# A change to a kernel

A Trainium2 kernel in Tile for eight cores. Each change is traced through the code before it is run; then its result is given, and at the end why.

## The inputs

From the reference program:

~~~python
D_MODEL = 1024
BATCH = 1
SEQ = 1024
DEPTH = 1
SB_HEADS = 8
SB_HEAD_DIM = 64
SB_WIDTH = SB_HEADS * SB_HEAD_DIM
Q_BLOCK = 128
ML_HEADS = 4
ML_HEAD_DIM = 128
ML_WIDTH = ML_HEADS * ML_HEAD_DIM
ML_CHUNK = 64
CONV_WIDTH = 4
N_BRANCH = 2
SPLIT_SIZES = (SB_WIDTH, SB_WIDTH, SB_WIDTH, SB_WIDTH,
               ML_WIDTH, ML_WIDTH, ML_WIDTH, ML_WIDTH, ML_WIDTH,
               ML_HEADS, ML_HEADS, D_MODEL, D_MODEL)
IN_COLS = 4 * SB_WIDTH + 5 * ML_WIDTH + 2 * ML_HEADS + N_BRANCH * D_MODEL
F_GATE_OFFSET = 4 * SB_WIDTH + 5 * ML_WIDTH + ML_HEADS
DEEPNORM_ALPHA = (2.0 * DEPTH) ** 0.25
DEEPNORM_BETA = (8.0 * DEPTH) ** -0.25
LN_EPS = 1e-5
kernel_name = "hybrid_stickbreak_mlstm_deepnorm_adaln"
_drawn_inputs = setup_float32
def setup_float32(seed: int = 0) -> dict:
    key = jax.random.key(0)
    ks = jax.random.split(key, 14)
    D = D_MODEL
    nrm = lambda k, shape: jax.random.normal(k, shape, jnp.float32)
    x = nrm(ks[0], (BATCH, SEQ, D))
    c = nrm(ks[1], (BATCH, D))
    w_ada = nrm(ks[2], (DEPTH, D, 3 * D)) * (0.1 * D ** -0.5)
    b_ada = 0.01 * nrm(ks[3], (DEPTH, 3 * D))
    w_in = nrm(ks[4], (DEPTH, D, IN_COLS)) * D ** -0.5
    b_in = 0.02 * nrm(ks[5], (DEPTH, IN_COLS))
    b_in = b_in.at[:, F_GATE_OFFSET:F_GATE_OFFSET + ML_HEADS].add(
        jnp.linspace(3.0, 6.0, ML_HEADS, dtype=jnp.float32))
    conv_w = nrm(ks[6], (DEPTH, CONV_WIDTH, 2 * ML_WIDTH)) * CONV_WIDTH ** -0.5
    conv_b = 0.02 * nrm(ks[7], (DEPTH, 2 * ML_WIDTH))
    ml_norm_g = 1.0 + 0.02 * nrm(ks[8], (DEPTH, ML_WIDTH))
    w_sb_proj = nrm(ks[9], (DEPTH, SB_WIDTH, D)) * (SB_WIDTH ** -0.5 * DEEPNORM_BETA)
    w_ml_proj = nrm(ks[10], (DEPTH, ML_WIDTH, D)) * (ML_WIDTH ** -0.5 * DEEPNORM_BETA)
    w_out = nrm(ks[11], (DEPTH, D, D)) * (D ** -0.5 * DEEPNORM_BETA)
    ln_g = 1.0 + 0.02 * nrm(ks[12], (DEPTH, D))
    ln_b = 0.02 * nrm(ks[13], (DEPTH, D))
    return {"x": x, "c": c, "w_ada": w_ada, "b_ada": b_ada, "w_in": w_in, "b_in": b_in,
            "conv_w": conv_w, "conv_b": conv_b, "ml_norm_g": ml_norm_g,
            "w_sb_proj": w_sb_proj, "w_ml_proj": w_ml_proj, "w_out": w_out,
            "ln_g": ln_g, "ln_b": ln_b}
def setup_float32(seed=0):
    import zlib
    import numpy as np
    out = dict(_drawn_inputs(seed))
    spreads = {}
    factors = {'b_ada': 8.0, 'conv_b': 8.0, 'ml_norm_g': 8.0, 'ln_g': 2.89, 'ln_b': 2.747}
    for name, (base, spread) in spreads.items():
        noise = np.random.default_rng([zlib.crc32(name.encode()), seed]).standard_normal(out[name].shape)
        drawn = base * np.exp(spread * noise) if base else spread * noise
        out[name] = __import__('jax').numpy.asarray(drawn.astype(out[name].dtype))
    for name, factor in factors.items():
        out[name] = (out[name] * factor).astype(out[name].dtype)
    return out
def setup_inputs():
    return {k: jnp.asarray(v).astype(jnp.bfloat16) for k, v in setup_float32(0).items()}
~~~

## The kernel

This version passes the check below.

~~~python
import concourse.bass as bass
from concourse import mybir
from concourse import libnrt
from concourse.replica_groups import get_dma_mask_from_physical, logical_to_physical_core_id
BF = mybir.dt.bfloat16
F32 = mybir.dt.float32
AF = mybir.ActivationFunctionType
OP = mybir.AluOpType
ALL8 = ("core_a", "core_b", "hbm")
G8 = [list(range(8))]
ALPHA = 2.0 ** 0.25
ALPHA_HI = 1.1875
EPS = 1e-5
QK_SCALE = 128.0 ** -0.5 / 4.0
def input_shard_spec():
    return {
        "w_ada": (None, None, ALL8),
        "b_ada": (None, ALL8),
    }
def kernel(tc, ins, outs):
    nc = tc.nc
    x, c, w_ada, b_ada, w_in, b_in = (ins[k] for k in ("x", "c", "w_ada", "b_ada", "w_in", "b_in"))
    conv_w, conv_b, ml_g = ins["conv_w"], ins["conv_b"], ins["ml_norm_g"]
    w_sb, w_ml, w_out, ln_g, ln_b = (ins[k] for k in ("w_sb_proj", "w_ml_proj", "w_out", "ln_g", "ln_b"))
    out = outs[0]
    NOSYNC = mybir.DependencyInfo(mybir.DependencyClass.NoSync, mybir.DependencyReason.DATA)
    SYNC = mybir.DependencyInfo(mybir.DependencyClass.Sync, mybir.DependencyReason.DATA)
    with (
        tc.sbuf_pool(name="sb", bufs=1) as sb,
        tc.sbuf_pool(name="rot", bufs=2) as rot,
        tc.sbuf_pool(name="rot4", bufs=4) as rot4,
        tc.psum_pool(name="psc", bufs=3) as psc,
        tc.psum_pool(name="pmm", bufs=3) as pmm,
        tc.psum_pool(name="pacc", bufs=2) as pacc,
    ):
        V, S, P, T, Q = nc.vector, nc.scalar, nc.gpsimd, nc.tensor, nc.sync
        def sc_(shape=(128, 512), dt=F32):
            return psc.tile(list(shape), dt, name="sc")
        def mm(shape=(128, 512), dt=F32):
            return pmm.tile(list(shape), dt, name="mm")
        def acc(shape=(128, 512), dt=F32):
            return pacc.tile(list(shape), dt, name="acc")
        def rsqrt_newton(v, eps, shape):
            I32 = mybir.dt.int32
            y = rot.tile(shape, F32, name="nwy")
            a = rot.tile(shape, F32, name="nwa")
            V.tensor_scalar(v, v, eps, None, OP.add)
            V.tensor_scalar(y[:].bitcast(I32), v.bitcast(I32), 1, None, OP.arith_shift_right)
            V.tensor_scalar(y[:].bitcast(I32), y[:].bitcast(I32), -1.0, 1597463007.0, OP.mult, OP.add)
            for it in range(3):
                V.tensor_tensor(a[:], y[:], y[:], OP.mult)
                V.scalar_tensor_tensor(a[:], a[:], -0.5, v, OP.mult, OP.mult)
                V.scalar_tensor_tensor(v if it == 2 else y[:], a[:], 1.5, y[:], OP.add, OP.mult)
        ccol = sb.tile([128, 8], BF, name="ccol")
        Q.dma_start(out=ccol[:], in_=c[0].rearrange("(p k) -> p k", k=8))
        ada = sb.tile([128, 8, 384], BF, name="ada", tag="ada")
        Q.dma_start(out=ada[:], in_=w_ada[0].rearrange("(p k) n -> p k n", k=8))
        bada = sb.tile([128, 3], BF, name="bada")
        Q.dma_start(out=bada[:], in_=b_ada[0].rearrange("(i p) -> p i", p=128))
        xs = sb.tile([128, 8, 1024], BF, name="xs")
        xv = x[0].rearrange("(t p) d -> p t d", p=128)
        xld = []
        def xload(lo, hi):
            xld.append(Q.dma_start(out=xs[:, :, 128 * lo:128 * hi], in_=xv[:, :, 128 * lo:128 * hi]))
        xload(0, 2)
        pidq = Q.partition_id()
        pidv = V.partition_id()
        pidt = T.partition_id()
        hq = pidq // 2
        wv_in = w_in[0].rearrange("(k p) n -> p k n", p=128)
        wqk = sb.tile([128, 8, 128], BF, name="wqk", tag="wqk")
        wzv = sb.tile([128, 8, 128], BF, name="wzv")
        wtm = sb.tile([128, 8, 130], BF, name="wtm")
        wmk = sb.tile([128, 8, 128], BF, name="wmk", tag="wmk")
        wmq = sb.tile([128, 8, 128], BF, name="wmq", tag="wmq")
        wmo = sb.tile([128, 8, 128], BF, name="wmo", tag="wmo")
        wmz = sb.tile([128, 8, 128], BF, name="wmz", tag="wmz")
        wgs = sb.tile([128, 8, 128], BF, name="wgs")
        wgm = sb.tile([128, 8, 128], BF, name="wgm")
        def wload(dst, off, n):
            Q.dma_start(out=dst, in_=wv_in[:, :, bass.ds(off, n)])
        wload(wqk[:, :, 0:64], pidq * 64, 64)
        wload(wqk[:, :, 64:128], pidq * 64 + 512, 64)
        xload(2, 4)
        xload(4, 6)
        xload(6, 8)
        NA, NBB = 9, 13
        NB = NA + NBB
        browa = sb.tile([NA, 128], BF, name="browa")
        V.memset(browa[:], 0.0)
        browb = sb.tile([NBB, 128], BF, name="browb")
        bi = b_in[0]
        sbb = bi[0:2048].rearrange("(r n) -> r n", r=4)[:, bass.ds(pidq * 64, 64)]
        Q.dma_start(out=browa[0:1, 0:128].rearrange("o (r n) -> o r n", r=2), in_=sbb[0:2, :].unsqueeze(0))
        Q.dma_start(out=browa[2:7, :], in_=bi[2048:4608].rearrange("(r n) -> r n", r=5)[:, bass.ds(hq * 128, 128)])
        Q.dma_start(out=browa[7:9, 0:1], in_=bi[4608:4616].rearrange("(r h) -> r h", r=2)[:, bass.ds(hq, 1)])
        Q.dma_start(out=browa[1:2, 0:64], in_=sbb[3:4, :])
        Q.dma_start(out=browa[1:2, 64:128], in_=sbb[2:3, :])
        wload(wtm[:, :, 0:128], hq * 128 + 3072, 128)
        wload(wtm[:, :, 128:129], hq + 4608, 1)
        wload(wtm[:, :, 129:130], hq + 4612, 1)
        wload(wmk[:], hq * 128 + 2560, 128)
        wload(wzv[:, :, 0:64], pidq * 64 + 1536, 64)
        wload(wzv[:, :, 64:128], pidq * 64 + 1024, 64)
        Q.dma_start(out=browb[0:2, :], in_=bi[4616:6664].rearrange("(r n) -> r n", r=2)[:, bass.ds(pidq * 128, 128)])
        Q.dma_start(out=browb[2:4, :], in_=conv_b[0].rearrange("(r n) -> r n", r=2)[:, bass.ds(hq * 128, 128)])
        for r in range(2):
            Q.dma_start(out=browb[4 + 4 * r:8 + 4 * r, :], in_=conv_w[0][:, bass.ds(hq * 128 + 512 * r, 128)])
        Q.dma_start(out=browb[12:13, :], in_=ml_g[0][bass.ds(hq * 128, 128)].unsqueeze(0))
        wload(wmq[:], hq * 128 + 2048, 128)
        wload(wmo[:], hq * 128 + 3584, 128)
        wload(wmz[:], hq * 128 + 4096, 128)
        wload(wgm[:], pidq * 128 + 5640, 128)
        wload(wgs[:], pidq * 128 + 4616, 128)
        wsb = sb.tile([128, 4, 1024], BF, name="wsb")
        wml = sb.tile([128, 4, 1024], BF, name="wml")
        wo = sb.tile([128, 8, 1024], BF, name="wo")
        Q.dma_start(out=wo[:], in_=w_out[0].rearrange("(k p) n -> p k n", p=128))
        Q.dma_start(out=wml[:], in_=w_ml[0].rearrange("(k p) n -> p k n", p=128))
        for r in range(8):
            Q.dma_start(
                out=wsb[16 * r:16 * r + 16, :, :],
                in_=w_sb[0][64 * r:64 * r + 64, :].rearrange("(g q) n -> q g n", q=16),
            )
        lngb = sb.tile([128, 1024], BF, name="lngb")
        lnbb = sb.tile([128, 1024], BF, name="lnbb")
        xo = sb.tile([128, 1024], BF, name="xo")
        Q.dma_start(out=xo[:], in_=x[0][bass.ds(pidq * 128, 128), :])
        Q.dma_start(out=lngb[:], in_=ln_g[0].partition_broadcast(128))
        Q.dma_start(out=lnbb[:], in_=ln_b[0].partition_broadcast(128))
        ident = sb.tile([128, 128], BF, name="ident")
        V.memset(ident[:], 0.0)
        P.affine_select(out=ident[:], in_=ident[:], compare_op=OP.not_equal, fill=1.0, base=0, pattern=[[-1, 128]], channel_multiplier=1)
        zt = sb.tile([128, 512], BF, name="zt")
        V.memset(zt[:], 0.0)
        def warm(n):
            w = acc()
            for _ in range(n):
                T.matmul(w[:], lhsT=zt[:, 0:128], rhs=zt[:], start=True, stop=True, skip_group_check=True)
        warm(10)
        cth = sb.tile([128, 8], F32, name="cth")
        S.activation(cth[:], ccol[:], AF.Tanh, scale=0.5)
        sc = sb.tile([128, 8], BF, name="silu_c")
        V.scalar_tensor_tensor(sc[:], cth[:], 1.0, ccol[:], OP.add, OP.mult)
        mps = acc()
        for i in range(3):
            for k in range(8):
                T.matmul(mps[:, i:i + 1], lhsT=ada[:, k, 128 * i:128 * i + 128], rhs=sc[:, k:k + 1], start=(k == 0), stop=(k == 7))
        warm(3)
        mown = sb.tile([128, 3], F32, name="mown")
        mo = V.scalar_tensor_tensor(mown[:], mps[:, 0:3], 0.5, bada[:], OP.mult, OP.add)
        for ld in xld[1:2]:
            tc.add_manual_dep(ld.ins, mo.ins.name, SYNC, reason="load order")
        mall = sb.tile([128, 8, 3], F32, name="mall")
        with tc.collective(replica_groups=G8, shared_outs=[mall[:]], sems=1, stream="m") as cc:
            cc.remote_dma_broadcast_einops(mall[:], mown[:], remote_sem=cc.sems[0], repeat="R p i -> S p R i")
            cc.wait_inc(cc.sems[0], 16, acquire=[mall[:]])
        modc = mall[:].rearrange("p r i -> p (r i)")
        onep = sb.tile([128, 16], F32, name="onep")
        V.tensor_scalar(onep[:], modc[:, 8:24], 1.0, None, OP.add)
        HW = 1152
        hT = sb.tile([128, 8, HW], BF, name="hT")
        V.memset(hT[:, :, 0:3], 0.0)
        V.memset(hT[:, :, 1027:HW], 0.0)
        kTa = sb.tile([104, 1024], BF, name="kTa")
        qTa = sb.tile([104, 1024], BF, name="qTa")
        def qk(k):
            for hf in range(2):
                r = T.matmul(qkp[hf][:], lhsT=wqk[:, k, :], rhs=hT[:, k, 3 + 512 * hf:515 + 512 * hf], start=(k == 0), stop=(k == 7), skip_group_check=True)
            return r
        def ev_v(k, lo, hi, tp):
            return V.tensor_scalar(hT[:, k, 3 + lo:3 + hi], tp[:, lo:hi], onep[:, k:k + 1], modc[:, k:k + 1], OP.mult, OP.add)
        def ev_s(k, lo, hi, tp):
            return S.activation(hT[:, k, 3 + lo:3 + hi], tp[:, lo:hi], AF.Identity, bias=modc[:, k:k + 1], scale=onep[:, k:k + 1])
        for k in range(8):
            if k == 6:
                qkp = [sc_(), mm()]
                for kk in range(6):
                    qk(kk)
            tp = (mm if k % 2 else sc_)((128, 1024), BF)
            for t in range(8):
                last_tp = T.transpose(tp[:, 128 * t:128 * t + 128], xs[:, t, 128 * k:128 * k + 128], ident[:])
            if k in (1, 3):
                warm(3)
            if k == 7:
                last_ev = ev_v(k, 512, 1024, tp)
                last_es = ev_s(k, 0, 512, tp)
                dsp = sb.tile([128, 1], F32, name="dsp")
                i_ = S.activation(dsp[:], onep[:, 0:1], AF.Softplus)
                tc.add_manual_dep(i_.ins, last_es.ins.name, NOSYNC, reason="table order")
            elif k % 2:
                ev_v(k, 0, 1024, tp)
            else:
                ev_s(k, 0, 1024, tp)
        qk(6)
        last_qk = qk(7)
        identf = sb.tile([128, 128], F32, name="identf")
        V.memset(identf[:], 0.0)
        P.affine_select(out=identf[:], in_=identf[:], compare_op=OP.not_equal, fill=1.0, base=0, pattern=[[-1, 128]], channel_multiplier=1)
        negmask = sb.tile([128, 128], BF, name="negmask")
        V.memset(negmask[:], 0.0)
        P.affine_select(out=negmask[:], in_=negmask[:], compare_op=OP.is_gt, fill=-30000.0, base=0, pattern=[[1, 128]], channel_multiplier=-1)
        negtri = sb.tile([128, 128], BF, name="negtri")
        V.memset(negtri[:], -1.0)
        P.affine_select(out=negtri[:], in_=negtri[:], compare_op=OP.is_ge, fill=0.0, base=0, pattern=[[-1, 128]], channel_multiplier=1)
        triinc = sb.tile([128, 128], F32, name="triinc")
        V.memset(triinc[:], 1.0)
        P.affine_select(out=triinc[:], in_=triinc[:], compare_op=OP.is_ge, fill=0.0, base=0, pattern=[[1, 128]], channel_multiplier=-1)
        mlmask = sb.tile([128, 128], F32, name="mlmask")
        V.memset(mlmask[:], 0.0)
        P.affine_select(out=mlmask[:], in_=mlmask[:], compare_op=OP.is_ge, fill=-1e30, base=0, pattern=[[1, 128]], channel_multiplier=-1)
        onesf = sb.tile([128, 128], F32, name="onesf")
        V.memset(onesf[:], 1.0)
        onesb = sb.tile([128, 128], BF, name="onesb")
        V.memset(onesb[:], 1.0)
        selT = sb.tile([128, 64], BF, name="selT")
        V.memset(selT[:], 0.0)
        V.memset(selT[:, 0:64:9], 1.0)
        sele = sb.tile([8, 2, 4], F32, name="sele")
        V.memset(sele[:], 0.0)
        P.affine_select(out=sele[:], in_=sele[:], compare_op=OP.not_equal, fill=1.0, base=0, pattern=[[-1, 2], [-2, 4]], channel_multiplier=1)
        sel8 = sb.tile([8, 1024], BF, name="sel8")
        V.memset(sel8[:], -1.0)
        P.affine_select(out=sel8[:], in_=sel8[:], compare_op=OP.is_gt, fill=0.0, base=0, pattern=[[-1, 8], [0, 128]], channel_multiplier=1)
        aid = sb.tile([128, 2, 128], BF, name="aid")
        V.tensor_scalar(aid[:, 0, :], ident[:], ALPHA_HI, None, OP.mult)
        V.tensor_scalar(aid[:, 1, :], ident[:], ALPHA - ALPHA_HI, None, OP.mult)
        epsc = sb.tile([128, 1], F32, name="epsc")
        V.memset(epsc[:], EPS)
        par = sb.tile([128, 2], F32, name="par")
        V.memset(par[:, 0:1], 0.0)
        V.memset(par[:, 1:2], 1.0)
        flag = sb.tile([128, 1], F32, name="flag")
        V.tensor_copy(flag[:], par[:, bass.ds(pidv % 2, 1)])
        bc = sb.tile([128, NB], F32, name="bc")
        bch = sb.tile([128, NB], F32, name="bch")
        bps = acc((128, NA), BF)
        tpa = T.transpose(bps[:], browa[:], ident[0:NA, 0:NA])
        bcp = V.tensor_copy(bc[:, 0:NA], bps[:])
        tc.add_manual_dep(bcp.ins, last_ev.ins.name, NOSYNC, reason="after h")
        tc.add_manual_dep(tpa.ins, last_tp.ins.name, NOSYNC, reason="after h")
        V.tensor_scalar(bch[:, 0:NA], bc[:, 0:NA], 0.5, None, OP.mult)
        b8 = sb.tile([128, 1], F32, name="b8")
        V.tensor_scalar(b8[:], bc[:, 0:1], 0.125, None, OP.mult)
        for hf in range(2):
            cols = slice(512 * hf, 512 * hf + 512)
            last_qe = V.tensor_scalar(kTa[0:64, cols], qkp[hf][64:128, :], bc[64:128, 0:1], None, OP.add)
            i_ = S.activation(qTa[0:64, cols], qkp[hf][0:64, :], AF.Identity, bias=b8[0:64, :], scale=0.125)
        P.memset(kTa[64:104, :], 0.0)
        P.memset(qTa[64:104, :], 0.0)
        P.tensor_copy(kTa[64:72, :], sel8[:])
        P.tensor_copy(kTa[96:104, :], sel8[:])
        diag = sb.tile([128, 8, 128], BF, name="diag")
        vps = acc()
        for r, w0, w in ((4, 0, 128), (7, 128, 1), (8, 129, 1)):
            i_ = T.matmul(vps[:, w0:w0 + w], lhsT=ident[0:NA, r:r + 1].to_broadcast([NA, 128]), rhs=browa[:, 0:w], start=True, stop=True)
            tc.add_manual_dep(i_.ins, last_qk.ins.name, NOSYNC, reason="after q, k")
        vrow = sb.tile([128, 130], F32, name="vrow")
        V.tensor_copy(vrow[:], vps[:, 0:130])
        bps2 = acc((128, NBB), BF)
        i_ = T.transpose(bps2[:], browb[:], ident[0:NBB, 0:NBB])
        tc.add_manual_dep(i_.ins, last_qk.ins.name, NOSYNC, reason="after q, k")
        i_ = V.tensor_copy(bc[:, NA:NB], bps2[:])
        tc.add_manual_dep(i_.ins, last_qe.ins.name, NOSYNC, reason="after q, k")
        V.tensor_scalar(bch[:, NA:NB], bc[:, NA:NB], 0.5, None, OP.mult)
        g1b = sb.tile([128, 1024], BF, name="g1b", tag="ada")
        dgs = sb.tile([128, 8, 128], BF, name="dgs")
        for i in range(8):
            P.tensor_scalar(dgs[:, i, :], ident[:], onep[:, 8 + i:9 + i], None, OP.mult)
        for hf in range(2):
            gps = acc()
            for i in range(4):
                dg = dgs[:, 4 * hf + i, :]
                i_ = T.matmul(gps[:, 128 * i:128 * i + 128], lhsT=onesb[:], rhs=dg, start=True, stop=True)
                tc.add_manual_dep(i_.ins, last_qk.ins.name, NOSYNC, reason="after q, k")
            i_ = V.tensor_copy(g1b[:, 512 * hf:512 * hf + 512], gps[:])
            tc.add_manual_dep(i_.ins, last_qe.ins.name, NOSYNC, reason="after q, k")
        wog = wo
        for k in range(8):
            P.tensor_tensor(wog[:, k, :], wo[:, k, :], g1b[:], OP.mult)
        sp = sb.tile([128, 8, 1024], BF, name="sp")
        last_sp = None
        def ranges(j):
            r = []
            if j < 4:
                r.append((128 * j, 512))
            r.append((max(512, 128 * j), 1024))
            return r
        def score(ps, j, lo, hi, rows, extra=None):
            w = hi - lo
            isd = lo <= 128 * j < hi
            last = extra is None and not isd
            T.matmul(ps[:, 0:w], lhsT=kTa[0:rows, 128 * j:128 * j + 128], rhs=qTa[0:rows, lo:hi], start=True, stop=last, skip_group_check=True)
            if isd:
                T.matmul(ps[:, 128 * j - lo:128 * j - lo + 128], lhsT=ident[:], rhs=negmask[:], start=False, stop=extra is None, skip_group_check=True)
            if extra is not None:
                T.matmul(ps[:, 0:w], lhsT=negtri[:], rhs=extra[:, lo:hi], start=False, stop=True, skip_group_check=True)
        for j in range(8):
            for lo, hi in ranges(j):
                ps = sc_()
                score(ps, j, lo, hi, 64)
                last_sp = S.activation(sp[:, j, lo:hi], ps[:, 0:hi - lo], AF.Softplus)
        vt = sb.tile([128, 8, 129], BF, name="vt")
        iff = sb.tile([128, 8, 2], F32, name="iff")
        V.memset(vt[:, :, 128:129], 1.0)
        for b in range(4):
            ps = mm((128, 2, 130))
            for u in range(2):
                t = 2 * b + u
                for k in range(8):
                    T.matmul(ps[:, u, :], lhsT=hT[:, k, 3 + 128 * t:131 + 128 * t], rhs=wtm[:, k, :], start=(k == 0), stop=(k == 7))
            V.tensor_tensor(iff[:, 2 * b:2 * b + 2, :], ps[:, :, 128:130], vrow[:, 128:130].unsqueeze(1).to_broadcast([128, 2, 2]), OP.add)
            V.tensor_tensor(vt[:, 2 * b:2 * b + 2, 0:128], ps[:, :, 0:128], vrow[:, 0:128].unsqueeze(1).to_broadcast([128, 2, 128]), OP.add)
        nlf = sb.tile([128, 8], F32, name="nlf")
        last_sp = S.activation(nlf[:], iff[:, :, 1], AF.Softplus, scale=-1.0)
        def act(*a, **k):
            i = S.activation(*a, **k)
            tc.add_manual_dep(i.ins, last_sp.ins.name, NOSYNC, reason="table order")
            return i
        sz = sb.tile([64, 1024], BF, name="sz")
        vT = sb.tile([128, 1024], BF, name="vT")
        vs = sb.tile([128, 8, 64], BF, name="vs")
        for hf in range(2):
            cols = slice(512 * hf, 512 * hf + 512)
            ps = mm()
            for k in range(8):
                T.matmul(ps[:], lhsT=wzv[:, k, :], rhs=hT[:, k, 3 + 512 * hf:515 + 512 * hf], start=(k == 0), stop=(k == 7))
            V.tensor_scalar(vT[64:128, cols], ps[64:128, :], bc[64:128, 1:2], None, OP.add)
            th = rot.tile([128, 512], BF, name="th")
            act(th[0:64, :], ps[0:64, :], AF.Tanh, scale=0.5, bias=bch[0:64, 1:2])
            yb = rot.tile([128, 512], BF, name="yb")
            act(yb[0:64, :], ps[0:64, :], AF.Identity, bias=bc[0:64, 1:2])
            V.scalar_tensor_tensor(sz[:, cols], th[0:64, :], 1.0, yb[0:64, :], OP.add, OP.mult)
        tp = mm((128, 8, 64), BF)
        for j in range(8):
            T.transpose(tp[:, j, :], vT[64:128, 128 * j:128 * j + 128], ident[64:128, 64:128])
        V.tensor_copy(vs[:], tp[:])
        gp = acc()
        T.matmul(gp[:, 0:8], lhsT=triinc[:], rhs=nlf[:], start=True, stop=True)
        T.matmul(gp[:, 8:16], lhsT=onesf[:], rhs=nlf[:], start=True, stop=True)
        tot = sb.tile([128, 9], F32, name="tot")
        V.memset(tot[:, 0:1], 0.0)
        V.tensor_copy(tot[:, 1:9], gp[:, 8:16])
        pre = sb.tile([128, 9], F32, name="pre")
        V.tensor_tensor_scan(pre[:], tot[:], tot[:], 0.0, OP.add, OP.bypass)
        nB = sb.tile([128, 8], F32, name="nB")
        V.tensor_tensor(nB[:], gp[:, 0:8], pre[:, 0:8], OP.add)
        av = sb.tile([128, 8], F32, name="av")
        V.tensor_tensor(av[:], nB[:], iff[:, :, 0], OP.add)
        gt = acc()
        T.transpose(gt[0:8, 0:128], av[:], identf[:])
        T.transpose(gt[0:8, 128:256], nB[:], identf[:])
        a8 = sb.tile([8, 256], F32, name="a8")
        V.tensor_copy(a8[:], gt[0:8, 0:256])
        cm8 = sb.tile([8, 128], F32, name="cm8")
        V.tensor_tensor_scan(cm8[:], a8[:, 0:128], a8[:, 0:128], -3e38, OP.max, OP.bypass)
        dcm = sb.tile([8, 8], F32, name="dcm")
        V.tensor_scalar(dcm[:], identf[0:8, 0:8], cm8[:, 127:128], None, OP.mult)
        gr = acc()
        T.matmul(gr[:, 0:8], lhsT=onesf[0:8, :], rhs=dcm[:], start=True, stop=True)
        Rr = sb.tile([128, 9], F32, name="Rr")
        V.memset(Rr[:, 0:1], 0.0)
        V.tensor_tensor_scan(Rr[:, 1:9], gr[:, 0:8], onesf[:, 0:8], 0.0, OP.max, OP.bypass)
        T.matmul(gr[0:8, 16:17], lhsT=Rr[0:1, 0:8], rhs=onesf[0:1, 0:1], start=True, stop=True)
        Rc = sb.tile([8, 1], F32, name="Rc")
        V.tensor_copy(Rc[:], gr[0:8, 16:17])
        off = (pidv % 2) * 64
        M8 = sb.tile([8, 64], F32, name="M8")
        V.tensor_scalar(M8[:], cm8[:, bass.ds(off, 64)], Rc[:], None, OP.max)
        x8 = sb.tile([8, 64], F32, name="x8")
        V.tensor_tensor(x8[:], a8[:, bass.ds(off + 128, 64)], M8[:], OP.subtract)
        M8d = sb.tile([8, 8, 64], F32, name="M8d")
        V.tensor_tensor(M8d[:], M8[:].unsqueeze(1).to_broadcast([8, 8, 64]), identf[0:8, 0:8].unsqueeze(2).to_broadcast([8, 8, 64]), OP.mult)
        Mbc = acc((128, 8, 64))
        T.matmul(Mbc[:].rearrange("p j t -> p (j t)"), lhsT=onesf[0:8, :], rhs=M8d[:].rearrange("p j t -> p (j t)"), start=True, stop=True)
        mml = sb.tile([128, 64], F32, name="mml")
        V.tensor_copy(mml[:], mlmask[:, bass.ds(off, 64)])
        am = sb.tile([128, 8, 64], F32, name="am")
        V.tensor_tensor(am[:], av[:].unsqueeze(2).to_broadcast([128, 8, 64]), mml[:].unsqueeze(1).to_broadcast([128, 8, 64]), OP.add)
        Ein = sb.tile([128, 8, 64], F32, name="Ein")
        V.tensor_tensor(Ein[:], am[:], Mbc[:], OP.subtract)
        Win = sb.tile([128, 8, 64], F32, name="Win")
        V.tensor_tensor(Win[:], Rr[:, 0:8].unsqueeze(2).to_broadcast([128, 8, 64]), Mbc[:], OP.subtract)
        wkin = sb.tile([128, 8], F32, name="wkin")
        V.tensor_tensor(wkin[:], av[:], Rr[:, 1:9], OP.subtract)
        dcin = sb.tile([128, 8], F32, name="dcin")
        V.tensor_tensor(dcin[:], Rr[:, 0:8], Rr[:, 1:9], OP.subtract)
        wk = sb.tile([128, 8], F32, name="wk")
        act(wk[:], wkin[:], AF.Exp)
        dec = sb.tile([128, 8], F32, name="dec")
        act(dec[:], dcin[:], AF.Exp)
        ex8 = sb.tile([8, 64], F32, name="ex8")
        act(ex8[:], x8[:], AF.Exp)
        Ew = sb.tile([128, 8, 64], BF, name="Ew")
        act(Ew[:], Ein[:], AF.Exp)
        Wq = sb.tile([128, 8, 64], BF, name="Wq")
        act(Wq[:], Win[:], AF.Exp)
        gx = acc()
        for e in range(2):
            T.matmul(gx[64 * e:64 * e + 64, 0:4], lhsT=ex8[:], rhs=sele[:, e, :], start=True, stop=True)
        expm = sb.tile([128, 4], F32, name="expm")
        V.tensor_copy(expm[:], gx[:, 0:4])
        for i in range(8):
            V.tensor_scalar(diag[:, i, :], ident[:], bc[:, 13 + i:14 + i], None, OP.mult)
        kpre = sb.tile([128, 1028], BF, name="kpre")
        V.memset(kpre[:, 0:3], 0.0)
        for hf in range(2):
            ps = mm()
            for k in range(8):
                T.matmul(ps[:], lhsT=wmk[:, k, :], rhs=hT[:, k, 3 + 512 * hf:515 + 512 * hf], start=(k == 0), stop=(k == 7))
            V.tensor_scalar(kpre[:, 3 + 512 * hf:515 + 512 * hf], ps[:], bc[:, 3:4], None, OP.add)
        kT = sb.tile([128, 1024], BF, name="kT")
        for hf in range(2):
            ps = mm()
            for tap in range(4):
                T.matmul(ps[:], lhsT=diag[:, 4 + tap, :], rhs=kpre[:, tap + 512 * hf:tap + 512 * hf + 512], start=(tap == 0), stop=(tap == 3))
            th = rot.tile([128, 512], BF, name="th")
            act(th[:], ps[:], AF.Tanh, scale=0.5, bias=bch[:, 12:13])
            yb = rot.tile([128, 512], BF, name="yb")
            act(yb[:], ps[:], AF.Identity, bias=bc[:, 12:13])
            V.scalar_tensor_tensor(kT[:, 512 * hf:512 * hf + 512], th[:], 1.0, yb[:], OP.add, OP.mult)
        offt = (pidt % 2) * 64
        def halves(k, lo, w, j0, j1):
            return hT[:, k, bass.ds(offt + lo, 1024)].rearrange("p (j w) -> p j w", w=128)[:, j0:j1, 0:w]
        qpre = sb.tile([128, 8, 67], BF, name="qpre")
        for e in range(2):
            ps = mm((128, 4, 67))
            for k in range(8):
                T.matmul(ps[:], lhsT=wmq[:, k, :], rhs=halves(k, 0, 67, 4 * e, 4 * e + 4), start=(k == 0), stop=(k == 7))
            V.tensor_scalar(qpre[:, 4 * e:4 * e + 4, :], ps[:], bc[:, 2:3], None, OP.add)
        V.tensor_scalar(qpre[:, 0, 0:3], qpre[:, 0, 0:3], flag[:], None, OP.mult)
        ps = mm((128, 8, 64))
        for tap in range(4):
            T.matmul(ps[:], lhsT=diag[:, tap, :], rhs=qpre[:, :, tap:tap + 64], start=(tap == 0), stop=(tap == 3))
        thq = rot.tile([128, 8, 64], BF, name="th")
        act(thq[:], ps[:], AF.Tanh, scale=0.5, bias=bch[:, 11:12])
        ybq = rot.tile([128, 8, 64], BF, name="yb")
        act(ybq[:], ps[:], AF.Identity, bias=bc[:, 11:12])
        qT = sb.tile([128, 8, 64], BF, name="qT")
        V.scalar_tensor_tensor(qT[:], thq[:], 1.0, ybq[:], OP.add, OP.mult)
        qs = sb.tile([128, 8, 64], BF, name="qs")
        V.scalar_tensor_tensor(qs[:], qT[:], QK_SCALE, Wq[:], OP.mult, OP.mult)
        po = mm((128, 8, 64))
        for k in range(8):
            T.matmul(po[:], lhsT=wmo[:, k, :], rhs=halves(k, 3, 64, 0, 8), start=(k == 0), stop=(k == 7))
        to = sb.tile([128, 8, 64], BF, name="to")
        act(to[:], po[:], AF.Tanh, scale=0.5, bias=bch[:, 5:6])
        pz = mm((128, 8, 64))
        for k in range(8):
            T.matmul(pz[:], lhsT=wmz[:, k, :], rhs=halves(k, 3, 64, 0, 8), start=(k == 0), stop=(k == 7))
        tz = sb.tile([128, 8, 64], BF, name="tz")
        act(tz[:], pz[:], AF.Tanh, scale=0.5, bias=bch[:, 6:7])
        zb = sb.tile([128, 8, 64], BF, name="zb")
        act(zb[:], pz[:], AF.Identity, bias=bc[:, 6:7])
        g1 = sb.tile([128, 8, 64], BF, name="g1")
        V.scalar_tensor_tensor(g1[:], to[:], 1.0, zb[:], OP.add, OP.mult)
        g2 = sb.tile([128, 8, 64], BF, name="g2")
        V.scalar_tensor_tensor(g2[:], tz[:], 1.0, g1[:], OP.add, OP.mult)
        gq = sb.tile([128, 1], F32, name="gq")
        V.tensor_scalar(gq[:], bc[:, 21:22], 0.25, None, OP.mult)
        kw = sb.tile([128, 8, 128], BF, name="kw")
        tp = mm((128, 8, 128), BF)
        for j in range(7):
            T.transpose(tp[:, j, :], kT[:, 128 * j:128 * j + 128], ident[:])
        V.tensor_tensor(kw[:, 0:7, :], tp[:, 0:7, :], wk[:, 0:7].unsqueeze(2).to_broadcast([128, 7, 128]), OP.mult)
        Cf = sb.tile([128, 8, 129], F32, name="Cf")
        Cb = sb.tile([128, 8, 129], BF, name="Cb")
        dps = []
        for j in range(7):
            if j % 3 == 0:
                dps.append(mm((128, 3, 129)))
            T.matmul(dps[-1][:, j % 3, :], lhsT=kw[:, j, :], rhs=vt[:, j, :], start=True, stop=True)
        for j in range(7):
            d = dps[j // 3][:, j % 3, :]
            if j == 0:
                V.tensor_copy(Cf[:, 1, :], d)
            else:
                V.scalar_tensor_tensor(Cf[:, j + 1, :], Cf[:, j, :], dec[:, j:j + 1], d, OP.mult, OP.add)
            S.copy(Cb[:, j + 1, :], Cf[:, j + 1, :])
        ps = mm((128, 8, 64))
        for j in range(8):
            T.matmul(ps[:, j, :], lhsT=kT[:, 128 * j:128 * j + 128], rhs=qT[:, j, :], start=True, stop=True)
        sT = sb.tile([128, 8, 64], BF, name="sT")
        V.scalar_tensor_tensor(sT[:], ps[:], QK_SCALE, Ew[:], OP.mult, OP.mult)
        hn = sb.tile([128, 4, 128], BF, name="hn")
        rden = sb.tile([128, 4], F32, name="rden")
        rd2 = sb.tile([128, 4], F32, name="rd2")
        mv = sb.tile([128, 4, 2], F32, name="mv")
        coef = sb.tile([128, 4], F32, name="coef")
        npss = []
        for gg in range(2):
            nps = mm((128, 2, 129))
            npss.append(nps)
            for u in range(2):
                g = 2 * gg + u
                for e in range(2):
                    j = 2 * g + e
                    o = nps[64 * e:64 * e + 64, u, :]
                    T.matmul(o, lhsT=sT[:, j, :], rhs=vt[:, j, :], start=True, stop=(j == 0))
                    if j:
                        T.matmul(o, lhsT=qs[:, j, :], rhs=Cb[:, j, :], start=False, stop=True)
            sl = slice(2 * gg, 2 * gg + 2)
            V.scalar_tensor_tensor(rden[:, sl], nps[:, :, 128], -1.0, expm[:, sl], OP.mult, OP.max)
            V.tensor_tensor(rden[:, sl], rden[:, sl], nps[:, :, 128], OP.max)
            for u in range(2):
                g = 2 * gg + u
                st = rot.tile([128, 6], F32, name="st")
                V.bn_stats(st[:], nps[:, u, 0:128])
                V.bn_aggr(mv[:, g, :], st[:])
        V.reciprocal(rden[:], rden[:])
        V.tensor_tensor(rd2[:], rden[:], rden[:], OP.mult)
        V.tensor_tensor(coef[:], mv[:, :, 1], rd2[:], OP.mult)
        rsqrt_newton(coef[:], EPS, [128, 4])
        V.tensor_tensor(coef[:], coef[:], rden[:], OP.mult)
        nmu = sb.tile([128, 4], F32, name="nmu")
        V.scalar_tensor_tensor(nmu[:], mv[:, :, 0], -1.0, coef[:], OP.mult, OP.mult)
        for g in range(4):
            src = npss[g // 2][:, g % 2, 0:128]
            if g % 2:
                act(hn[:, g, :], src, AF.Identity, bias=nmu[:, g:g + 1], scale=coef[:, g:g + 1])
            else:
                V.tensor_scalar(hn[:, g, :], src, mv[:, g, 0:1], coef[:, g:g + 1], OP.subtract, OP.mult)
        tph = mm((128, 4, 128), BF)
        for g in range(4):
            T.transpose(tph[:, g, :], hn[:, g, :], ident[:])
        mls = sb.tile([128, 8, 64], BF, name="mls")
        V.scalar_tensor_tensor(mls[:].rearrange("p j t -> p (j t)"), tph[:].rearrange("p g t -> p (g t)"), gq[:], g2[:].rearrange("p j t -> p (j t)"), OP.mult, OP.mult)
        mlr = sb.tile([128, 8, 64], BF, name="mlr")
        with tc.collective(replica_groups=G8, shared_outs=[mlr[:]], sems=1, stream="ml") as cc:
            cc.remote_dma_broadcast_einops(mlr[:], mls[:], remote_sem=cc.sems[0], rearrange="R p S t -> S p R t")
            cc.wait_inc(cc.sems[0], 16, acquire=[mlr[:]])
        tps = sc_()
        for jj in range(4):
            for hf in (1, 0):
                for o in range(2):
                    j = 2 * jj + o
                    if hf == 0 and j > 3:
                        continue
                    lo = max(512 * hf, 128 * j)
                    pb = 64 * hf + 32 * o
                    T.matmul(tps[pb:pb + 8, lo - 512 * hf:512], lhsT=selT[:, 8 * j:8 * j + 8], rhs=sp[:, j, lo:512 * hf + 512], start=(jj == 0), stop=(jj == (3 if hf else 1)), skip_group_check=True)
        V.tensor_copy(qTa[64:72, 0:512], tps[0:8, :])
        act(qTa[96:104, 128:512], tps[32:40, 128:512], AF.Identity)
        V.tensor_copy(qTa[64:72, 512:1024], tps[64:72, :])
        act(qTa[96:104, 512:1024], tps[96:104, :], AF.Identity)
        avp = [acc(), acc()]
        for j in range(8):
            for lo, hi in ranges(j):
                ps = sc_()
                score(ps, j, lo, hi, 104, extra=sp[:, j, :])
                at = rot4.tile([128, 512], BF, name="at")
                act(at[:, 0:hi - lo], ps[:, 0:hi - lo], AF.Exp)
                hf = lo // 512
                T.matmul(avp[hf][0:64, lo - 512 * hf:hi - 512 * hf], lhsT=vs[:, j, :], rhs=at[:, 0:hi - lo], start=(j == 0), stop=(j == (3 if hf == 0 else 7)), skip_group_check=True)
        sbs = sb.tile([64, 8, 128], BF, name="sbs")
        sbsf = sbs[:].rearrange("p s t -> p (s t)")
        for hf in range(2):
            cols = slice(512 * hf, 512 * hf + 512)
            V.scalar_tensor_tensor(sbsf[:, cols], avp[hf][0:64, :], 0.5, sz[:, cols], OP.mult, OP.mult)
        ysr = sb.tile([128, 4, 128], BF, name="ysr")
        with tc.collective(replica_groups=G8, shared_outs=[ysr[:]], sems=1, stream="sb") as cc:
            cc.remote_dma_broadcast_einops(ysr[:], sbs[:], remote_sem=cc.sems[0], rearrange="R (g q) S t -> S (R q) g t", sizes={"q": 16})
            cc.wait_inc(cc.sems[0], 16, acquire=[ysr[:]])
        gsr = sb.tile([128, 8, 128], BF, name="gsr")
        gmr = sb.tile([128, 8, 128], BF, name="gmr")
        for w, bcol, dst, nm in ((wgm, 10, gmr, "gm"), (wgs, 9, gsr, "gs")):
            sgm = sb.tile([128, 1024], BF, name="sg" + nm)
            for hf in range(2):
                ps = sc_()
                for k in range(8):
                    T.matmul(ps[:], lhsT=w[:, k, :], rhs=hT[:, k, 3 + 512 * hf:515 + 512 * hf], start=(k == 0), stop=(k == 7))
                tg = rot.tile([128, 512], F32, name="tg")
                act(tg[:], ps[:], AF.Tanh, scale=0.5, bias=bch[:, bcol:bcol + 1])
                V.tensor_scalar(sgm[:, 512 * hf:512 * hf + 512], tg[:], 0.5, 0.5, OP.mult, OP.add)
            with tc.collective(replica_groups=G8, shared_outs=[dst[:]], sems=1, stream=nm) as cc:
                cc.remote_dma_broadcast_einops(dst[:], sgm[:].rearrange("p (s t) -> p s t", s=8), remote_sem=cc.sems[0], rearrange="R p S t -> S p R t")
                cc.wait_inc(cc.sems[0], 16, acquire=[dst[:]])
        mlk = mlr[:].rearrange("p (h e) t -> p h (e t)", e=2)
        u = sb.tile([128, 8, 128], BF, name="u", tag="wmq")
        uf = u[:].rearrange("p r t -> p (r t)")
        tm_ = sb.tile([128, 1024], BF, name="tm_", tag="wqk")
        ts_ = sb.tile([128, 1024], BF, name="ts_", tag="wmk")
        for hf in range(2):
            cols = slice(512 * hf, 512 * hf + 512)
            ysb = sc_()
            for i in range(4):
                for k in range(4):
                    T.matmul(ysb[:, 128 * i:128 * i + 128], lhsT=wsb[:, k, 128 * (4 * hf + i):128 * (4 * hf + i) + 128], rhs=ysr[:, k, :], start=(k == 0), stop=(k == 3))
            last_ts = V.tensor_tensor(ts_[:, cols], ysb[:], gsr[:].rearrange("p r t -> p (r t)")[:, cols], OP.mult)
        for hf in range(2):
            cols = slice(512 * hf, 512 * hf + 512)
            yml = mm()
            for i in range(4):
                for k in range(4):
                    T.matmul(yml[:, 128 * i:128 * i + 128], lhsT=wml[:, k, 128 * (4 * hf + i):128 * (4 * hf + i) + 128], rhs=mlk[:, k, :], start=(k == 0), stop=(k == 3))
            i_ = V.tensor_tensor(tm_[:, cols], yml[:], gmr[:].rearrange("p r t -> p (r t)")[:, cols], OP.mult)
            tc.add_manual_dep(i_.ins, last_ts.ins.name, NOSYNC, reason="order")
            V.tensor_tensor(uf[:, cols], ts_[:, cols], tm_[:, cols], OP.add)
        yps = [acc(), acc()]
        st2 = sb.tile([128, 4, 6], F32, name="st2")
        for hf in range(2):
            for a in range(2):
                T.matmul(yps[hf][:], lhsT=aid[:, a, :], rhs=xo[:, 512 * hf:512 * hf + 512], start=(a == 0), stop=False, skip_group_check=True)
        for hf in range(2):
            for k in range(4):
                T.matmul(yps[hf][:], lhsT=u[:, k, :], rhs=wog[:, k, 512 * hf:512 * hf + 512], start=False, stop=False, skip_group_check=True)
        for q in range(4):
            for k in range(4, 8):
                T.matmul(yps[q // 2][:, 256 * (q % 2):256 * (q % 2) + 256], lhsT=u[:, k, :], rhs=wog[:, k, 256 * q:256 * q + 256], start=False, stop=(k == 7), skip_group_check=True)
        for q in range(4):
            V.bn_stats(st2[:, q, :], yps[q // 2][:, 256 * (q % 2):256 * (q % 2) + 256])
        mv2 = sb.tile([128, 2], F32, name="mv2")
        V.bn_aggr(mv2[:], st2[:].rearrange("p a b -> p (a b)"))
        rs = sb.tile([128, 1], F32, name="rs")
        sq = sb.tile([128, 1], F32, name="sq")
        o1 = sb.tile([128, 1024], BF, name="o1", tag="wmz")
        fin = sb.tile([128, 1024], BF, name="fin", tag="wmo")
        h0, h1 = slice(0, 512), slice(512, 1024)
        act(sq[:], mv2[:, 1:2], AF.Sqrt, bias=epsc[:])
        V.scalar_tensor_tensor(o1[:, h0], yps[0][:], mv2[:, 0:1], lngb[:, h0], OP.subtract, OP.mult)
        V.reciprocal(rs[:], sq[:])
        nb2 = sb.tile([128, 1], F32, name="nb2")
        V.scalar_tensor_tensor(nb2[:], mv2[:, 0:1], -1.0, rs[:], OP.mult, OP.mult)
        act(o1[:, h1], yps[1][:], AF.Identity, bias=nb2[:], scale=rs[:])
        V.scalar_tensor_tensor(fin[:, h0], o1[:, h0], rs[:], lnbb[:, h0], OP.mult, OP.add)
        V.tensor_tensor(o1[:, h1], o1[:, h1], lngb[:, h1], OP.mult)
        V.tensor_tensor(fin[:, h1], o1[:, h1], lnbb[:, h1], OP.add)
        full = xs
        ov = out[0].rearrange("(r p) d -> p r d", p=128)
        with tc.collective(replica_groups=G8, shared_outs=[full[:]], sems=7, stream="fin") as cc:
            for arm in tc.SwitchCoreId([mybir.EngineType.Pool], n=128):
                rank = arm.logical % 8
                base = arm.logical - rank
                dst = logical_to_physical_core_id(base, arm.node_id_4)
                if rank == 0:
                    cc.wait_entry_barrier(synchronizes=[])
                    for src in range(1, 8):
                        phys = logical_to_physical_core_id(base + src, arm.node_id_4)
                        mask = get_dma_mask_from_physical(phys, dst)
                        cc.wait_inc(cc.sems[src - 1], 2 * bin(mask).count("1"), acquire=[full[:, src, :]])
                else:
                    pa = libnrt.PhysicalAddress.from_phys(dst)
                    mask = get_dma_mask_from_physical(arm.pa.phys, dst)
                    for cols in (h0, h1):
                        cc.remote_dma(full[:, rank, cols], fin[:, cols], remote_sem=cc.sems[rank - 1], pid=pa.pnc, routing_id=pa.rid, dma_engine_mask=mask)
        Q.dma_start(out=ov[:, 0, :], in_=fin[:])
        for r_ in range(1, 8):
            Q.dma_start(out=ov[:, r_, :], in_=full[:, r_, :])
~~~

## The check

Each version is built for the chip and then run in the instruction-level simulator with its race detector on. The run must end, and the outputs must be finite and agree with the reference within bounds. A version can fail by a data race, a semaphore race, a deadlock, NaN or inf, wrong values, a read of memory that it has not written, or a refusal by the build. The simulator fills memory that was never written with NaN and refuses most reads of bytes that still belong to an earlier tile. Tile gives a tile its slot at its first write; tiles of one tag take their slots in the order in which the code first writes them, while other ready work may be reordered; a deadlock over slots is found when the kernel is built.

## Change 1, to the kernel above

~~~diff
--- before.py
+++ after.py
@@ -172,27 +172,20 @@
             return V.tensor_scalar(hT[:, k, 3 + lo:3 + hi], tp[:, lo:hi], onep[:, k:k + 1], modc[:, k:k + 1], OP.mult, OP.add)
         def ev_s(k, lo, hi, tp):
             return S.activation(hT[:, k, 3 + lo:3 + hi], tp[:, lo:hi], AF.Identity, bias=modc[:, k:k + 1], scale=onep[:, k:k + 1])
+        qkp = [sc_(), mm()]
         for k in range(8):
-            if k == 6:
-                qkp = [sc_(), mm()]
-                for kk in range(6):
-                    qk(kk)
             tp = (mm if k % 2 else sc_)((128, 1024), BF)
             for t in range(8):
                 last_tp = T.transpose(tp[:, 128 * t:128 * t + 128], xs[:, t, 128 * k:128 * k + 128], ident[:])
-            if k in (1, 3):
-                warm(3)
-            if k == 7:
-                last_ev = ev_v(k, 512, 1024, tp)
-                last_es = ev_s(k, 0, 512, tp)
-                dsp = sb.tile([128, 1], F32, name="dsp")
-                i_ = S.activation(dsp[:], onep[:, 0:1], AF.Softplus)
-                tc.add_manual_dep(i_.ins, last_es.ins.name, NOSYNC, reason="table order")
-            elif k % 2:
-                ev_v(k, 0, 1024, tp)
-            else:
-                ev_s(k, 0, 1024, tp)
-        qk(6)
+            if k == 1:
+                warm(2)
+            last_ev = ev_v(k, 384, 1024, tp)
+            last_es = ev_s(k, 0, 384, tp)
+            if k:
+                qk(k - 1)
+        dsp = sb.tile([128, 1], F32, name="dsp")
+        i_ = S.activation(dsp[:], onep[:, 0:1], AF.Softplus)
+        tc.add_manual_dep(i_.ins, last_es.ins.name, NOSYNC, reason="table order")
         last_qk = qk(7)
         identf = sb.tile([128, 128], F32, name="identf")
         V.memset(identf[:], 0.0)
@@ -275,9 +268,6 @@
                 tc.add_manual_dep(i_.ins, last_qk.ins.name, NOSYNC, reason="after q, k")
             i_ = V.tensor_copy(g1b[:, 512 * hf:512 * hf + 512], gps[:])
             tc.add_manual_dep(i_.ins, last_qe.ins.name, NOSYNC, reason="after q, k")
-        wog = wo
-        for k in range(8):
-            P.tensor_tensor(wog[:, k, :], wo[:, k, :], g1b[:], OP.mult)
         sp = sb.tile([128, 8, 1024], BF, name="sp")
         last_sp = None
         def ranges(j):
@@ -300,23 +290,68 @@
                 ps = sc_()
                 score(ps, j, lo, hi, 64)
                 last_sp = S.activation(sp[:, j, lo:hi], ps[:, 0:hi - lo], AF.Softplus)
-        vt = sb.tile([128, 8, 129], BF, name="vt")
+        def to_partner(dst, src, stream):
+            with tc.collective(replica_groups=G8, shared_outs=[dst], sems=1, stream=stream) as cc:
+                for arm in tc.SwitchCoreId([mybir.EngineType.Pool], n=128):
+                    rank = arm.logical % 8
+                    peer = logical_to_physical_core_id(arm.logical - rank + (rank ^ 1), arm.node_id_4)
+                    pa = libnrt.PhysicalAddress.from_phys(peer)
+                    mask = get_dma_mask_from_physical(arm.pa.phys, peer)
+                    back = get_dma_mask_from_physical(peer, arm.pa.phys)
+                    cc.remote_dma(dst, src, remote_sem=cc.sems[0], pid=pa.pnc, routing_id=pa.rid, dma_engine_mask=mask)
+                    cc.wait_inc(cc.sems[0], bin(back).count("1"), acquire=[dst])
+        own = (pidt % 2) * 512
+        VW = 134
+        vx = sb.tile([128, 2, 4, VW], BF, name="vx")
+        vxf = vx[:].bitcast(F32)
         iff = sb.tile([128, 8, 2], F32, name="iff")
-        V.memset(vt[:, :, 128:129], 1.0)
-        for b in range(4):
+        V.memset(vx[:, 0, :, 128:130], 1.0)
+        for b in range(2):
             ps = mm((128, 2, 130))
             for u in range(2):
                 t = 2 * b + u
                 for k in range(8):
-                    T.matmul(ps[:, u, :], lhsT=hT[:, k, 3 + 128 * t:131 + 128 * t], rhs=wtm[:, k, :], start=(k == 0), stop=(k == 7))
-            V.tensor_tensor(iff[:, 2 * b:2 * b + 2, :], ps[:, :, 128:130], vrow[:, 128:130].unsqueeze(1).to_broadcast([128, 2, 2]), OP.add)
-            V.tensor_tensor(vt[:, 2 * b:2 * b + 2, 0:128], ps[:, :, 0:128], vrow[:, 0:128].unsqueeze(1).to_broadcast([128, 2, 128]), OP.add)
+                    T.matmul(ps[:, u, :], lhsT=hT[:, k, bass.ds(own + 3 + 128 * t, 128)], rhs=wtm[:, k, :], start=(k == 0), stop=(k == 7))
+            V.tensor_tensor(vxf[:, 0, 2 * b:2 * b + 2, 65:67], ps[:, :, 128:130], vrow[:, 128:130].unsqueeze(1).to_broadcast([128, 2, 2]), OP.add)
+            V.tensor_tensor(vx[:, 0, 2 * b:2 * b + 2, 0:128], ps[:, :, 0:128], vrow[:, 0:128].unsqueeze(1).to_broadcast([128, 2, 128]), OP.add)
+        to_partner(vx[:, 1], vx[:, 0], "pv")
+        slot = [pidt % 2, (pidt + 1) % 2]
+        V.tensor_copy(iff[:, 0:4, :], vxf[:, bass.ds(pidv % 2, 1), :, 65:67].rearrange("p s j w -> p (s j) w"))
+        V.tensor_copy(iff[:, 4:8, :], vxf[:, bass.ds((pidv + 1) % 2, 1), :, 65:67].rearrange("p s j w -> p (s j) w"))
+        vt = sb.tile([128, 8, 130], BF, name="vt")
+        V.tensor_copy(vt[:, 0:4, :], vx[:, bass.ds(pidv % 2, 1), :, 0:130].rearrange("p s j w -> p (s j) w"))
+        V.tensor_copy(vt[:, 4:8, :], vx[:, bass.ds((pidv + 1) % 2, 1), :, 0:130].rearrange("p s j w -> p (s j) w"))
         nlf = sb.tile([128, 8], F32, name="nlf")
         last_sp = S.activation(nlf[:], iff[:, :, 1], AF.Softplus, scale=-1.0)
         def act(*a, **k):
             i = S.activation(*a, **k)
             tc.add_manual_dep(i.ins, last_sp.ins.name, NOSYNC, reason="table order")
             return i
+        for i in range(8):
+            V.tensor_scalar(diag[:, i, :], ident[:], bc[:, 13 + i:14 + i], None, OP.mult)
+        kpre = sb.tile([128, 2, 260], BF, name="kpre")
+        for e in range(2):
+            ps = mm()
+            for k in range(8):
+                T.matmul(ps[:, 0:259], lhsT=wmk[:, k, :], rhs=hT[:, k, bass.ds(own + 256 * e, 259)], start=(k == 0), stop=(k == 7))
+            V.tensor_scalar(kpre[:, e, 0:259], ps[:, 0:259], bc[:, 3:4], None, OP.add)
+        V.tensor_scalar(kpre[:, 0, 0:3], kpre[:, 0, 0:3], flag[:], None, OP.mult)
+        kx = sb.tile([128, 2, 512], BF, name="kx")
+        ps = mm((128, 2, 256))
+        for tap in range(4):
+            T.matmul(ps[:], lhsT=diag[:, 4 + tap, :], rhs=kpre[:, :, tap:tap + 256], start=(tap == 0), stop=(tap == 3))
+        th = rot.tile([128, 512], BF, name="th")
+        act(th[:], ps[:].rearrange("p e t -> p (e t)"), AF.Tanh, scale=0.5, bias=bch[:, 12:13])
+        yb = rot.tile([128, 512], BF, name="yb")
+        act(yb[:], ps[:].rearrange("p e t -> p (e t)"), AF.Identity, bias=bc[:, 12:13])
+        V.scalar_tensor_tensor(kx[:, 0, :], th[:], 1.0, yb[:], OP.add, OP.mult)
+        to_partner(kx[:, 1], kx[:, 0], "pk")
+        kxl = kx[:].rearrange("p s t -> p (s t)")
+        def kT(j):
+            return kxl[:, bass.ds(slot[j // 4] * 512 + 128 * (j % 4), 128)]
+        wog = wo
+        for k in range(8):
+            P.tensor_tensor(wog[:, k, :], wo[:, k, :], g1b[:], OP.mult)
         sz = sb.tile([64, 1024], BF, name="sz")
         vT = sb.tile([128, 1024], BF, name="vT")
         vs = sb.tile([128, 8, 64], BF, name="vs")
@@ -400,25 +435,6 @@
             T.matmul(gx[64 * e:64 * e + 64, 0:4], lhsT=ex8[:], rhs=sele[:, e, :], start=True, stop=True)
         expm = sb.tile([128, 4], F32, name="expm")
         V.tensor_copy(expm[:], gx[:, 0:4])
-        for i in range(8):
-            V.tensor_scalar(diag[:, i, :], ident[:], bc[:, 13 + i:14 + i], None, OP.mult)
-        kpre = sb.tile([128, 1028], BF, name="kpre")
-        V.memset(kpre[:, 0:3], 0.0)
-        for hf in range(2):
-            ps = mm()
-            for k in range(8):
-                T.matmul(ps[:], lhsT=wmk[:, k, :], rhs=hT[:, k, 3 + 512 * hf:515 + 512 * hf], start=(k == 0), stop=(k == 7))
-            V.tensor_scalar(kpre[:, 3 + 512 * hf:515 + 512 * hf], ps[:], bc[:, 3:4], None, OP.add)
-        kT = sb.tile([128, 1024], BF, name="kT")
-        for hf in range(2):
-            ps = mm()
-            for tap in range(4):
-                T.matmul(ps[:], lhsT=diag[:, 4 + tap, :], rhs=kpre[:, tap + 512 * hf:tap + 512 * hf + 512], start=(tap == 0), stop=(tap == 3))
-            th = rot.tile([128, 512], BF, name="th")
-            act(th[:], ps[:], AF.Tanh, scale=0.5, bias=bch[:, 12:13])
-            yb = rot.tile([128, 512], BF, name="yb")
-            act(yb[:], ps[:], AF.Identity, bias=bc[:, 12:13])
-            V.scalar_tensor_tensor(kT[:, 512 * hf:512 * hf + 512], th[:], 1.0, yb[:], OP.add, OP.mult)
         offt = (pidt % 2) * 64
         def halves(k, lo, w, j0, j1):
             return hT[:, k, bass.ds(offt + lo, 1024)].rearrange("p (j w) -> p j w", w=128)[:, j0:j1, 0:w]
@@ -461,7 +477,7 @@
         kw = sb.tile([128, 8, 128], BF, name="kw")
         tp = mm((128, 8, 128), BF)
         for j in range(7):
-            T.transpose(tp[:, j, :], kT[:, 128 * j:128 * j + 128], ident[:])
+            T.transpose(tp[:, j, :], kT(j), ident[:])
         V.tensor_tensor(kw[:, 0:7, :], tp[:, 0:7, :], wk[:, 0:7].unsqueeze(2).to_broadcast([128, 7, 128]), OP.mult)
         Cf = sb.tile([128, 8, 129], F32, name="Cf")
         Cb = sb.tile([128, 8, 129], BF, name="Cb")
@@ -469,7 +485,7 @@
         for j in range(7):
             if j % 3 == 0:
                 dps.append(mm((128, 3, 129)))
-            T.matmul(dps[-1][:, j % 3, :], lhsT=kw[:, j, :], rhs=vt[:, j, :], start=True, stop=True)
+            T.matmul(dps[-1][:, j % 3, :], lhsT=kw[:, j, :], rhs=vt[:, j, 0:129], start=True, stop=True)
         for j in range(7):
             d = dps[j // 3][:, j % 3, :]
             if j == 0:
@@ -479,7 +495,7 @@
             S.copy(Cb[:, j + 1, :], Cf[:, j + 1, :])
         ps = mm((128, 8, 64))
         for j in range(8):
-            T.matmul(ps[:, j, :], lhsT=kT[:, 128 * j:128 * j + 128], rhs=qT[:, j, :], start=True, stop=True)
+            T.matmul(ps[:, j, :], lhsT=kT(j), rhs=qT[:, j, :], start=True, stop=True)
         sT = sb.tile([128, 8, 64], BF, name="sT")
         V.scalar_tensor_tensor(sT[:], ps[:], QK_SCALE, Ew[:], OP.mult, OP.mult)
         hn = sb.tile([128, 4, 128], BF, name="hn")
@@ -496,7 +512,7 @@
                 for e in range(2):
                     j = 2 * g + e
                     o = nps[64 * e:64 * e + 64, u, :]
-                    T.matmul(o, lhsT=sT[:, j, :], rhs=vt[:, j, :], start=True, stop=(j == 0))
+                    T.matmul(o, lhsT=sT[:, j, :], rhs=vt[:, j, 0:129], start=True, stop=(j == 0))
                     if j:
                         T.matmul(o, lhsT=qs[:, j, :], rhs=Cb[:, j, :], start=False, stop=True)
             sl = slice(2 * gg, 2 * gg + 2)
@@ -644,5 +660,5 @@
                     for cols in (h0, h1):
                         cc.remote_dma(full[:, rank, cols], fin[:, cols], remote_sem=cc.sems[rank - 1], pid=pa.pnc, routing_id=pa.rid, dma_engine_mask=mask)
         Q.dma_start(out=ov[:, 0, :], in_=fin[:])
-        for r_ in range(1, 8):
+        for r_ in (1, 4, 5, 2, 6, 3, 7):
             Q.dma_start(out=ov[:, r_, :], in_=full[:, r_, :])
~~~

### Trace

1. Hunks, in order.
 - Head: `qkp = [sc_(), mm()]` moves above the loop. Each k evacuates with both V (384:1024) and S (0:384), and `qk(k - 1)` follows. `warm` shrinks, and `dsp` moves after the loop.
 - The `wog` multiplies (Pool) move later.
 - New `to_partner`, streams "pv" and "pk". `vx` replaces half of the `vt`/`iff` work; `vt` becomes 130 wide.
 - `diag`, `kpre` and the K conv move up, with half the tokens per core. `kx` and `kT(j)` replace `kT`.
 - Readers of `kT` and `vt` are adapted. The order of the output stores is permuted.

2. Can the early `qkp` starve the PSUM tags? The pools are 3+3+2 = 8 banks, and a bf16 (128,1024) tile is 2 KiB, one bank. The slot comes at first write, not at `sc_()`.
 - Tag sc is first written in the order tp0, qkp[0] (at k=1), tp2, tp4, tp6. qkp[0] holds one slot and the tps alternate over two.
 - tp4 needs only tp0's two evacuations, which wait for nothing later.
 - Tag mm: tp1, qkp[1], tp3, tp5, tp7. tp5 needs tp1 released, by `ev_v(1)` and `ev_s(1)`.
 - `qk(0)` at k=1 needs hT[:,0], written by both evacuations of tp0, already traced. There is no cycle.

3. Does `qk` still accumulate all eight terms? The calls are k=1..7 giving qk(0)..qk(6), then `last_qk = qk(7)`. Start comes at 0 and stop at 7. `first_mm` clears bits over its own bank only, and the transposes interleaved go to other tiles' banks, so the partial sums survive. Columns 3..386 come from S and 387..1026 from V; together they are tokens 0..1023.

4. V and S now read one tp bank for every k. The Trainium skill's PSUM page says that two engines on one bank and quadrant collide even when both read. Both accesses go through the one tile `tp`, and Tile orders any two engines on one bank within a tensor. That costs time, not correctness. `last_tp`, `last_ev` and `last_es` are all bound after the loop, for k=7, and each manual edge that uses them stays on one engine: `tpa` on T, `bcp` on V, `dsp` on S.

5. `vx` layout. A row is 134 bf16 = 268 bytes = 67 fp32, and a slot is 1072 bytes; both divide by 4. fp32 65:67 is bytes 260..267, which is bf16 130:134. The memset fills 128:130, b=0 and b=1 fill 0:128 and the gates for j 0..3. Slot 0 is therefore completely written before `to_partner(vx[:, 1], vx[:, 0], "pv")` reads it, with no unwritten gap.

6. Token indices. `own` is 0 or 512. lhsT begins at own+3+128t; even: 3, 131, 259, 387; odd: 515 up to 899, ending at 1027 of 1152. Even cores hold tokens 0..511 in slot 0, odd cores 512..1023 in slot 0.
 - `iff[:, 0:4]` reads slot pid%2: 0 on even, 1 on odd; both are tokens 0..511. `iff[:, 4:8]` reads the other. `vt` does the same.
 - The merge "(s j)" has s of size 1, with s step 4×67=268 over j step 67 (536 over 134 in bf16), so it is a plain merge.
 - Partners are rank and rank^1, which share `hq = pidq // 2`, hence the same head weights and `vrow`.

7. Exchange semaphore. Each core sends one `remote_dma` with the mask from itself to its peer, and waits for `bin(back).count("1")`, the mask from peer to itself. In "fin" two DMAs per source meet `2 * bin(mask).count("1")`, so one DMA gives one count per mask bit; the values agree. Only the peer targets `cc.sems[0]`, so no other increment can meet the wait.
 - Is the missing `cc.wait_entry_barrier` a hole? In "fin" it is called only on rank 0, which sends nothing; the senders go straight to `remote_dma`. Here every rank sends. How the builder handles entry for senders is not printed. `vx` and `kx` have tags of their own in a one-buffer pool, so no earlier tile's readers would be overrun.

8. Could two cores wait on each other? In each arm the send precedes the wait, on both partners. In the code Pool's order is pv, pk, then `wog`. "pk" needs `kx[:, 0]`, whose `act` calls are placed behind `last_sp` (nlf), which needs `iff`, which needs pv. pk cannot become ready before pv, and pv needs nothing from pk. No cycle.

9. Does the bf16 carriage harm the fp32 gates? `remote_dma` has the same dtype on both sides, so bytes go unchanged. V reads columns 130:134 only through `vxf`, as fp32; the `vt` copies stop at 130. A low half can have a bf16 NaN pattern (exponent bits all ones, about one in 256), but no engine interprets it as bf16. Whether the simulator would object to such a pattern inside a DMA is not shown.

10. K conv. e=0 reads hT columns own..own+258, e=1 own+256..own+514; the last end is 512+256+259=1027. Index i of kpre is token own+256e-3+i.
 - For even cores the first three hold bias only and are multiplied by flag 0; for odd cores flag is 1 and they are tokens 509..511. e=1 has true neighbours in both cases.
 - Taps read up to 3+256=259, so unwritten column 259 is untouched.
 - Output 2×256 fp32 is exactly one bank. `diag[:, 4 + tap]` uses bc 17..20, written by the `bps2` copy earlier.

11. `kT(j)`: offset slot[j//4]*512 + 128*(j%4). Even: j=0 → 0, j=3 → 384, j=4 → 512, j=7 → 896. Odd: j=0 → 512, j=4 → 0, j=7 → 384; slot 1 there is tokens 0..511. Correct, ending at 1024 at most. The register offset on a PE operand is the form of `halves`, now also for lhsT and a transpose input; the Trainium skill does not say otherwise.

12. `wog`: `wo` and `g1b` are written earlier and `wog`'s readers come at the end. `vt[:, j, 0:129]` matches 129-wide outputs. Space: vx adds 2144 bytes, kpre shrinks from 2056 to 1040, kx equals old kT at 2048; growth is about 1.1 KiB against a total roughly 198,000 bytes of about 208 KiB. The store order (1, 4, 5, 2, 6, 3, 7) names each rank once.

13. Weighing: no index, count or order was found wrong. The riskiest access is the parity-indexed read of slot 1 of `vx`, closed by `cc.wait_inc(cc.sems[0], bin(back).count("1"), acquire=[dst])`. Doubt remains over builder behaviour for the size-changing bitcast, partial `shared_outs`, and NaN patterns. The forecast is a pass.

Verdict before the run: it passes the check (chance of passing: 75 in 100).

### Result

The version produced NaN or inf.

~~~text
concourse.bass_interp.WorkerFailure: Worker process crashed during simulation: 1 (exit code 1), 2 (exit code 1), 3 (exit code 1), 4 (exit code 1), 5 (exit code 1), 6 (exit code 1), 7 (exit code 1), 8 (exit code 1)
Worker 1 raised bass_rust.NonfiniteError: vx_500 has 10 nan elements, 0.014575559701492536%
(The other workers' errors are in this exception's `raised`, and on stderr.)
~~~

## Trying a fix

Worker 1's message counts 10 NaN elements in `vx_500`. As 0.0145756 percent, 10 means 68608 elements, which is 128 × 4 × 134: one whole slot read as bf16. Only `to_partner(vx[:, 1], vx[:, 0], "pv")` takes a slot so; the `vt` copies stop at column 130. Unwritten memory would likely come in whole columns. The slot holds fp32 gates in bf16 columns 130:134, and a gate's low half can have all exponent bits set, the case step 9 left open. The DMA's bf16 operand makes these halves NaN. The repair can carry the slot as fp32: each word then takes its exponent from a finite bf16 value or a gate's high half. Making the tile itself fp32 suits a check by tile dtype or operand dtype. `kx` holds only real bf16 values.

~~~diff
--- before.py
+++ after.py
@@ -303,6 +303,6 @@
         own = (pidt % 2) * 512
         VW = 134
-        vx = sb.tile([128, 2, 4, VW], BF, name="vx")
-        vxf = vx[:].bitcast(F32)
+        vxf = sb.tile([128, 2, 4, VW // 2], F32, name="vxf")
+        vx = vxf[:].bitcast(BF)
         iff = sb.tile([128, 8, 2], F32, name="iff")
         V.memset(vx[:, 0, :, 128:130], 1.0)
@@ -315,5 +315,5 @@
             V.tensor_tensor(vxf[:, 0, 2 * b:2 * b + 2, 65:67], ps[:, :, 128:130], vrow[:, 128:130].unsqueeze(1).to_broadcast([128, 2, 2]), OP.add)
             V.tensor_tensor(vx[:, 0, 2 * b:2 * b + 2, 0:128], ps[:, :, 0:128], vrow[:, 0:128].unsqueeze(1).to_broadcast([128, 2, 128]), OP.add)
-        to_partner(vx[:, 1], vx[:, 0], "pv")
+        to_partner(vxf[:, 1], vxf[:, 0], "pv")
         slot = [pidt % 2, (pidt + 1) % 2]
         V.tensor_copy(iff[:, 0:4, :], vxf[:, bass.ds(pidv % 2, 1), :, 65:67].rearrange("p s j w -> p (s j) w"))
~~~

Every fp32 word of a slot is now finite, and the bf16 view is read only in columns 0:130, so neither view meets a NaN pattern. Bytes, offsets, semaphore counts and space stay the same. The new risk is the narrowing bitcast with a parity-indexed slice; the larger one is a fault behind the exchange, such as a register offset on a transpose input or an entry race. A pass is more likely than not. Chance of passing: 74 in 100.

The patched version passed the check.

The run confirms that the slot passes the check when it is sent as fp32, and that the check finds no second fault behind it; the patched version was not run on a chip. The bytes stored, sent and read are the same as before, so the patch quiets the check and corrects no value. It gives up nothing of the change, and `kx` needs no such mend. The run did not test separately whether the tile's dtype matters besides the operands'.

## Why change 1 failed

The deciding rule, that an element which is NaN in the operand's dtype is refused although it is only moved, comes from the message. About 4 of a slot's 1024 low halves are expected to be such patterns. Before the change, the gates were written straight into `iff`, declared fp32, and were never sent.

On a chip a same-dtype DMA copies bytes, and the gates are read only as fp32, so only the checker objects.

The trace in hindsight. Step 9 stood on the fault and passed it by. It gave the rate of about one in 256 but never multiplied: 1024 gates per slot makes some NaN pattern nearly certain on each core. The printed check lists "NaN or inf" as a failure of its own, beside the demand that the outputs be finite, and the operands of `to_partner(vx[:, 1], vx[:, 0], "pv")` are declared `BF`. Those lines were enough to put this doubt first. That "no engine interprets it as bf16" did not clear the transfer, whose operands are bf16. Step 13 ranked the parity-indexed read as riskiest, yet the patched version keeps that read and passes.

Steps 7 and 8 treat `cc.wait_inc` as a wait within the arm. By default it executes nothing and holds no engine; later accesses to the buffers in `acquire=[dst]` wait. The no-cycle conclusion is unaffected. Step 12's total of roughly 198,000 bytes has no sum behind it and is too low, since the tags sum to about 202,000, though its growth of about 1.1 KiB recounts correctly.

To carry over. When a change packs fp32 values into a tile declared bf16 and moves those bytes, check which dtype the transfer's operand carries. Where the low halves are spread evenly, their number times 254/65,536 is the count of NaN patterns that a finiteness check can be expected to find.
